# A change to a kernel

A Trainium2 kernel in Tile. Each change is traced through the code before it is run; then its result is given, and at the end why.

## The inputs

From the reference program:

~~~python
D_MODEL = 1024
BATCH = 1
SEQ = 256
DEPTH = 2
GRID_W = 64
CTX_LEN = 256
Q_BLOCK = 128
ROPE_THETA = 10000.0
NORM_EPS = 1e-6
N_MOD = 6
GQA_HEADS = 8
GQA_KV_HEADS = 2
GQA_GROUP = GQA_HEADS // GQA_KV_HEADS
GQA_HEAD_DIM = 64
GQA_WIDTH = GQA_HEADS * GQA_HEAD_DIM
LRU_WIDTH = 512
LRU_BLOCKS = 8
LRU_BLOCK_W = LRU_WIDTH // LRU_BLOCKS
CONV_WIDTH = 4
CONV_PAD = (1, 2)
LRU_C = 8.0
MLA_HEADS = 8
MLA_NOPE = 64
MLA_ROPE = 32
MLA_V = 64
MLA_Q_LORA = 384
MLA_KV_LORA = 256
MLA_WIDTH = MLA_HEADS * MLA_V
N_BRANCHES = 3
IN_WIDTHS = (GQA_WIDTH, GQA_KV_HEADS * GQA_HEAD_DIM, GQA_KV_HEADS * GQA_HEAD_DIM, LRU_WIDTH, LRU_WIDTH,
             MLA_Q_LORA, MLA_KV_LORA, MLA_ROPE, N_BRANCHES * D_MODEL)
IN_WIDTH = sum(IN_WIDTHS)
N_EXPERTS = 16
N_GROUPS = 4
EXPERTS_PER_GROUP = N_EXPERTS // N_GROUPS
TOPK_GROUPS = 1
GROUP_SCORE_TOPK = 2
TOP_K = 2
EXPERT_FF = 512
ROUTED_SCALE = 1.0
kernel_name = 'hybrid_gqa_rglru_mla_moe_prefix'
~~~

The reference program's inputs, by name, type and shape:

~~~text
x: float32 [1, 256, 1024]
c: float32 [1, 1024]
ctx: float32 [1, 256, 1024]
c_ctx: float32 [1024]
w_mod: float32 [2, 1024, 6144]
b_mod: float32 [2, 6144]
norm_mix: float32 [2, 1024]
norm_ffn: float32 [2, 1024]
w_in: float32 [2, 1024, 5536]
gqa_q_norm: float32 [2, 64]
gqa_k_norm: float32 [2, 64]
conv_w: float32 [2, 4, 512]
conv_b: float32 [2, 512]
lru_w_a: float32 [2, 2, 8, 64, 64]
lru_b_a: float32 [2, 2, 512]
lru_w_i: float32 [2, 2, 8, 64, 64]
lru_b_i: float32 [2, 2, 512]
lru_lam: float32 [2, 2, 512]
mla_q_a_norm: float32 [2, 384]
mla_w_qb: float32 [2, 384, 768]
mla_kv_a_norm: float32 [2, 256]
mla_w_kvb: float32 [2, 256, 1024]
w_branch_attn: float32 [2, 512, 1024]
w_branch_lru: float32 [2, 512, 1024]
w_branch_mla: float32 [2, 512, 1024]
w_out: float32 [2, 1024, 1024]
router_w: float32 [1024, 16]
router_bias: float32 [16]
moe_w_gate: float32 [2, 16, 1024, 512]
moe_w_up: float32 [2, 16, 1024, 512]
moe_w_down: float32 [2, 16, 512, 1024]
final_norm: float32 [1024]
~~~

## The kernel

This version passes the check below. Parts that the changes do not touch are left out, as marked.

~~~python
import collections
import itertools
import math
from contextlib import ExitStack
import concourse.bass as bass
import concourse.tile as tile
from concourse import mybir
from concourse.bass import ds
F32 = mybir.dt.float32
F32R = mybir.dt.float32r
BF = mybir.dt.bfloat16
I32 = mybir.dt.int32
AF = mybir.ActivationFunctionType
OP = mybir.AluOpType
AX = mybir.AxisListType
PSUM = bass.MemoryType.PSUM
DRAM = bass.MemoryType.DRAM
D = 1024
KC = D // 128
NL = 2
EPS = 1e-6
NE = 16
# ... lines 23 to 25 left out
WG = 2048
SPLIT = 512
NS = 2
ND = NE - NS
DCAP = (192,) + (128,) * 4 + (64,) * 9
XB = (9, 7)
# ... lines 32 to 37 stand in the diff
XL = 9
XJ = 4
XR = XJ * NE * (XL + 4) + NE
FILL = ((0.5, 0.75, 0.5), (1.0, 1.75, 0.5))
_FIELDS = [
# ... lines 43 to 49 stand in the diff
    _OFF[_n] = (_o, _w)
    _o += _w
NCONST = _o
class Net:
    def __init__(self, tc, ins, out, ctx):
        self.tc, self.nc, self.I, self.out, self.ctx = tc, tc.nc, ins, out, ctx
        e = ctx.enter_context
        self.const = e(tc.tile_pool(name="const", bufs=1))
        self.small = e(tc.tile_pool(name="small", bufs=4))
        self.wp = e(tc.tile_pool(name="wp", bufs=4))
        self.ps = e(tc.tile_pool(name="ps", bufs=1, space=PSUM))
        self.dr = e(tc.tile_pool(name="dr", bufs=1, space=DRAM))
# ... lines 62 to 64 left out
        self.modAB, self.norms = {}, {}
        self.units, self.rate, self.credit = iter(()), 0, 0
        self.ready = collections.deque()
    def c(self, name):
        o, w = _OFF[name]
        return self.cp[:, o:o + w]
    def acc(self):
        return self.ps.tile([128, 512], F32, name="acc", bufs=4)
    def at(self):
        return self.ps.tile([128, 512], F32, name="at", bufs=2)
    def tp(self):
        return self.ps.tile([128, 512], F32, name="tp", bufs=2)
# ... lines 77 to 86 left out
    def copy(self, out, in_):
        self.flip ^= 1
        if self.flip:
            self.nc.scalar.copy(out, in_)
        else:
            self.nc.vector.tensor_copy(out, in_)
    def feed(self, rate, *units):
        self.drain()
        self.units, self.rate, self.credit = itertools.chain(*units), rate, 0.0
# ... lines 96 to 100 left out
    def drain(self):
        for _ in self.units:
            pass
    def mm3(self, acc, ah, al, bh, bl, start, stop):
        nc = self.nc
        nc.tensor.matmul(acc, ah, bh, start=start, stop=False)
        nc.tensor.matmul(acc, ah, bl, start=False, stop=False)
        nc.tensor.matmul(acc, al, bh, start=False, stop=stop)
# ... lines 109 to 118 left out
        h = self.sp.tile([128, SPLIT], F32R, name="wh")[:, :m * n].rearrange("p (m n) -> p m n", m=m)
# ... lines 120 to 126 left out
        for pair in ((2, 3), (0, 1)):
# ... lines 128 to 144 left out
    def proj_tok(self, ws, lh, ll, tiles, evac, first=0, pre=()):
# ... lines 146 to 175 left out
    def setup(self):
# ... lines 177 to 182 left out
        self.tri = const.tile([128, 128], BF, name="trib")
        nc.vector.tensor_copy(self.tri, self.c("tri"))
        self.ones = const.tile([128, 128], BF, name="onesb")
        nc.vector.memset(self.ones, 1.0)
        self.one = self.c("iota")[:, 1:2]
        self.rb = const.tile([128, NE], F32, name="rb")
        nc.vector.tensor_scalar(self.rb, self.c("rbias"), 0.5, None, op0=OP.add)
        self.toki = const.tile([128, 4, 2], BF, name="toki")
        for t in range(4):
            nc.vector.memset(self.toki[:, t, 0:1], 128.0 * t)
            nc.vector.tensor_copy(self.toki[:, t, 1:2], self.c("tok"))
# ... lines 194 to 199 stand in the diff
            x = T.tile([128, 16], F32, name="lx")
            z = T.tile([128, 16], F32, name="lz")
            z2 = T.tile([128, 16], F32, name="lz2")
            s = T.tile([128, 16], F32, name="lser")
            lam = self.c("lam")
            nc.vector.tensor_scalar(s, lam, -1.0, None, op0=OP.mult)
            nc.vector.tensor_tensor(z, lam, s, op=OP.max)
            nc.scalar.activation(x, z, AF.Exp, scale=-1.0)
# ... lines 208 to 222 left out
    def mod_steps(self, l, g):
# ... lines 224 to 226 left out
        ps = self.at() if (l, g) == (0, 1) else self.acc()
# ... lines 228 to 234 left out
        row = bias
# ... lines 236 to 246 left out
        if g:
            X = self.const.tile([128, 2, 8], F32, name=f"mod{l}{g}")
# ... lines 249 to 264 left out
    def mod_row(self, dst, l, g, j0, s):
        t = self.modd[l][g - 1]
        src = bass.AP(tensor=t.tensor, offset=t.offset + (32 * j0 + s) * 512, ap=[[0, 128], [32 * 512, 2], [1, 512]])
        self.nc.gpsimd.dma_start(dst.rearrange("p (j n) -> p j n", j=2), src)
    def norm_r(self, x, junk):
        ss = self.small.tile([128, 1], F32, name="ss")
        self.nc.scalar.activation(junk, x, AF.Square, accum_out=ss)
        return self.rstd(ss, 1, D)
# ... lines 273 to 276 left out
    def first_in(self, hp, hh, hl):
        nc = self.nc
        xT = hp.tile([128, 8, 512], F32, name="xT")
# ... lines 280 to 303 left out
        def mod(c):
            ps = self.tp()
# ... lines 306 to 309 left out
            row = hp.tile([128, 512], F32, name="row", bufs=2)
# ... lines 311 to 321 left out
        def parts(n, w, k, m):
            h = hp.tile([128, m, w.shape[2]], F32R, name=f"{n}h", bufs=2)
            lo = hp.tile([128, m, w.shape[2]], F32R, name=f"{n}l", bufs=2)
            nc.scalar.copy(h, w[:, k:k + m])
            nc.vector.tensor_sub(lo, w[:, k:k + m], h.bitcast(F32))
            return h, lo
# ... lines 328 to 381 left out
        dr = hp.tile([128, 128], F32, name="dr", bufs=2)
# ... lines 383 to 404 left out
        for pr, (ha, hb) in enumerate(pairs):
            pts = {h: pool.tile([128, 4, 256], F32, name="pt", bufs=2) for h in (ha, hb)}
# ... lines 407 to 601 left out
        t1 = T.tile([128, 4, 32], F32, name="rm")
# ... lines 603 to 700 left out
    def branch(self, l, b, o, T, th, m, mh=None, ml=None, ws=None):
# ... lines 702 to 726 left out
    def after_mix(self, l, XP, tiles, mh, ml, x, h2, ws, oh=None):
        nc = self.nc
        nt = len(tiles)
        rt = self.routing_tiles(XP, l, nt)
        rw = self.c("rw").rearrange("p (k e) -> p k e", e=NE)
        with self.pool("am", side="left" if l else "right") as T:
            G = {}
            xT = {1: T.tile([128, 8, 256], F32, name="xT")} if l else {}
            def rows(s):
                g1 = T.tile([128, D], F32, name="g1")
                self.mod_row(g1, l, 1, 0, s)
                for t in (2 * s, 2 * s + 1):
                    nc.scalar.dma_start(x[t], self.xsrc(l, t))
                if l == 0:
                    A2, B2 = (T.tile([128, D], F32, name=n) for n in ("A2", "B2"))
                    self.mod_row(B2, l, 1, 2, s)
                    self.mod_row(A2, l, 2, 0, s)
                At, Bt = self.modAB[l, 2], self.modAB[l, 1]
                wr = T.tile([128, 8, 32], F32, name="wr")
                wb = T.tile([128, 8, NE], F32, name="wb")
                cl = T.tile([128, NE], F32, name="cl", bufs=2)
                full = [128, 8, NE]
                nc.vector.memset(wr, 0.0)
                nc.vector.tensor_mul(wr[:, :, :NE], rw, At[:, s, :, None].to_broadcast(full))
                nc.vector.tensor_mul(wb, rw, Bt[:, s, :, None].to_broadcast(full))
                a = self.at()
                nc.tensor.matmul(a[:, :128], self.one.to_broadcast([128, 128]), wb.rearrange("p k e -> p (k e)"),
                                 start=True, stop=True)
                nc.vector.tensor_reduce(cl, a[:, :128].rearrange("p (k e) -> p e k", e=NE), axis=AX.X, op=OP.add)
                G[s] = (g1, wr, cl) + ((A2, B2) if l == 0 else ())
            ssq = {}
            def proj(s, n):
                cols = slice(n * 512, (n + 1) * 512)
                def put(t, a):
                    y = T.tile([128, 512], F32, name="ytmp", bufs=2)
                    nc.vector.scalar_tensor_tensor(y, a, 0.5, G[s][0][:, cols], op0=OP.mult, op1=OP.mult)
                    nc.vector.tensor_add(x[t][:, cols], x[t][:, cols], y)
                    if n == 0:
                        ssq[t] = self.small.tile([128, 2], F32, name="ssq")
                    nc.scalar.activation(y, x[t][:, cols], AF.Square, accum_out=ssq[t][:, n:n + 1])
                self.proj_tok(ws[n], mh, ml, (2 * s, 2 * s + 1), put, tiles[0])
            def flip(s, n):
                if s not in xT:
                    xT[s] = T.tile([128, 8, 256], F32, name="xT")
# ... lines 771 to 776 left out
            def route(s):
# ... lines 778 to 794 left out
                nc.vector.tensor_reduce(lg, tp[:, :256].rearrange("p (t j e) -> p t e j", t=2, j=4)[:, :, :NE, :],
                                        axis=AX.X, op=OP.add)
# ... lines 797 to 818 left out
            if nt == 4:
# ... lines 820 to 830 left out
                self.ranks(T, rt, 0)
# ... lines 832 to 835 left out
                next(rt["pick"])
                self.ranks(T, rt, 2)
                mark(2)
            else:
                rows(1)
# ... lines 841 to 845 left out
                self.ranks(T, rt, 0)
        return rt
    def routing_tiles(self, pool, l, nt):
        r = {}
        r["r"] = pool.tile([128, nt], F32, name="rr")
        for n, w, dt in (("oh1", NE, F32), ("oh2", NE, F32), ("rk", NE, F32), ("rm", NE, F32), ("asg", NE, BF),
                         ("w1", 1, F32), ("w2", 1, F32)):
            r[n] = pool.tile([128, nt, w], dt, name="r" + n)
# ... lines 854 to 861 stand in the diff
        r["ctl"] = pool.tile([1, 1 + XL], I32, name="rctl")
        return r
    def choose(self, T, rt, lg, i0):
        nc = self.nc
        V = nc.vector
        t2 = slice(i0, i0 + 2)
        def tl(name, *shape):
            return T.tile([128, 2] + list(shape), F32, name="c" + name)
        sc, sel, th = tl("sc", NE), tl("sel", NE), tl("th", NE)
        nc.scalar.activation(th, lg, AF.Tanh, scale=0.5)
        V.scalar_tensor_tensor(sel, th, 0.5, self.rb[:, None, :].to_broadcast([128, 2, NE]), op0=OP.mult, op1=OP.add)
        ps, m1 = T.tile([128, 8, 6], F32, name="cps"), tl("m1", 4)
        s4 = sel.rearrange("p t (g e) -> p (t g) e", g=4)
        V.tensor_add(ps[:, :, 0:3], s4[:, :, 0:3], s4[:, :, 1:4])
        V.tensor_add(ps[:, :, 3:5], s4[:, :, 0:2], s4[:, :, 2:4])
        V.tensor_add(ps[:, :, 5:6], s4[:, :, 0:1], s4[:, :, 3:4])
        V.tensor_reduce(m1.rearrange("p t g -> p (t g)"), ps, axis=AX.X, op=OP.max)
        V.tensor_scalar(sc, th, 0.5, 0.5, op0=OP.mult, op1=OP.add)
        def first_max(src, n):
# ... lines 881 to 883 left out
            V.tensor_reduce(mx, src, axis=AX.X, op=OP.max)
            for i in range(2):
                V.scalar_tensor_tensor(cd[:, i, :n], src[:, i], mx[:, i:i + 1], self.c("adj")[:, NE - n:], op0=OP.is_ge,
                                       op1=OP.mult)
            V.tensor_reduce(fm, cd[:, :, :n], axis=AX.X, op=OP.max)
            return cd, fm
        def put(dst, cd, fm, n, op, f):
            for i in range(2):
                V.tensor_scalar(dst[:, i], cd[:, i, :n], fm[:, i:i + 1], f, op0=op, op1=OP.mult)
# ... lines 893 to 905 left out
        pr, w1, w2, tot = tl("pr", NE), tl("w1", 1), tl("w2", 1), tl("tot", 1)
        V.tensor_mul(pr, o1, sc)
        V.tensor_reduce(w1, pr, axis=AX.X, op=OP.add)
        V.tensor_mul(pr, o2, sc)
        V.tensor_reduce(w2, pr, axis=AX.X, op=OP.add)
        V.tensor_add(tot, w1, w2)
        V.reciprocal(tot, tot)
        V.tensor_mul(rt["w1"][:, t2], w1, tot)
        V.tensor_mul(rt["w2"][:, t2], w2, tot)
        if "idx" not in rt:
            V.tensor_mul(rt["we"], o1, rt["w1"].to_broadcast([128, 2, NE]))
            V.tensor_mul(pr, o2, rt["w2"].to_broadcast([128, 2, NE]))
            V.tensor_add(rt["we"], rt["we"], pr)
    def ranks(self, T, rt, i0):
        nc = self.nc
        V = nc.vector
        ps = self.at()
        for i in (i0, i0 + 1):
            o = ps[:, (i - i0) * NE:(i - i0 + 1) * NE]
            for j in range(i):
                nc.tensor.matmul(o, self.ones, rt["asg"][:, j], start=j == 0, stop=False)
            nc.tensor.matmul(o, self.tri, rt["asg"][:, i], start=i == 0, stop=True)
        t2 = slice(i0, i0 + 2)
        p3 = ps[:, :2 * NE].rearrange("p (t e) -> p t e", e=NE)
        V.scalar_tensor_tensor(rt["rm"][:, t2], p3, 1.0, rt["asg"][:, t2], op0=OP.add, op1=OP.mult)
        V.tensor_copy(rt["rk"][:, t2], p3)
    def tokens(self, oh, out, src):
        for t in range(4):
# ... lines 934 to 950 stand in the diff
            p = slice(i * 128 // n, (i + 1) * 128 // n)
            V.tensor_reduce(ws[p], ps[p, 5 * i + 2:5 * i + 5], axis=AX.X, op=OP.add)
    def extras(self, l, rt, cn, cap, big):
        nc = self.nc
        V = nc.vector
# ... lines 956 to 958 left out
        fg, on, po1, wv = (big[:, o + i * nb:o + (i + 1) * nb] for i in range(4))
# ... lines 960 to 966 left out
        V.tensor_tensor_scan(po1, on, fl1, 0.0, op0=OP.mult, op1=OP.add)
        p2 = big[:, :XL * nb].rearrange("p (i n) -> p i n", i=XL)
        ls = rt["ls"]
        for k in range(2):
            if k == 0:
                V.tensor_mul(wv, fl1, self.c("xe"))
# ... lines 973 to 976 left out
            for i in range(XL):
                V.scalar_tensor_tensor(p2[:, i], po1, float(i + 1), wv, op0=OP.is_equal, op1=OP.mult)
            V.tensor_reduce(ls[:, 1 + XL * k:1 + XL * (k + 1)], p2, axis=AX.X, op=OP.add)
        V.tensor_copy(ls[:, 0:1], po1[:, nb - 1:nb])
        V.tensor_copy(rt["ctl"], ls[0:1, :1 + XL])
    def counts(self, T, rt, nt):
        nc = self.nc
        ct = self.at()
        for i in range(nt):
            nc.tensor.matmul(ct[:, :NE], self.ones, rt["asg"][:, i], start=i == 0, stop=i == nt - 1)
# ... lines 987 to 993 left out
        self.extras(1, rt, cn, cap, big)
    def slots(self, T, P, rt):
        nc = self.nc
        V = nc.vector
        nt = 4
# ... lines 999 to 1010 stand in the diff
            oh = P.tile([128, nt * 128], BF, name="xoh", bufs=2).rearrange("p (t n s) -> p t n s", t=nt, n=n)
            V.tensor_tensor(oh, pl[:, None, None, :128 // n].to_broadcast(f4), src[:, :, :, None].to_broadcast(f4),
                            op=OP.is_equal)
            return oh.rearrange("p t n s -> p t (n s)")
        cn = self.counts(T, rt, nt)
        ps = self.at()[:, :2]
        self.tokens(marked(P, rt["rm"][:, :, 1:2]), ps, self.toki)
        ids = P.tile([128, 1], F32, name="ids")
        V.tensor_reduce(ids, ps, axis=AX.X, op=OP.add)
        V.tensor_copy(rt["idx1"], ids)
        yield
        ky = T.tile([128, NE], F32, name="xky")
        cm = T.tile([128, ND, ND], F32, name="xcm")
        pm = T.tile([128, ND, ND], F32, name="xpm")
        rk = T.tile([128, ND], F32, name="xrk")
        full = [128, ND, ND]
        V.scalar_tensor_tensor(ky, cn, float(NE), self.c("adj"), op0=OP.mult, op1=OP.add)
        kd = ky[:, NS:]
        V.tensor_tensor(cm, kd[:, None, :].to_broadcast(full), kd[:, :, None].to_broadcast(full), op=OP.is_gt)
        V.tensor_reduce(rk, cm, axis=AX.X, op=OP.add)
        V.tensor_tensor(pm, rk[:, :, None].to_broadcast(full), self.c("iota")[:, None, :ND].to_broadcast(full),
                        op=OP.is_equal)
        pt = pm.rearrange("p e q -> p q e")
        V.tensor_tensor(cm, pt, self.c("iota")[:, None, NS:].to_broadcast(full), op=OP.mult)
        V.tensor_reduce(rk, cm, axis=AX.X, op=OP.add)
        V.tensor_copy(rt["perm"], rk[0:1])
        P, big = yield
        rp = T.tile([128, nt, ND], F32, name="xrp")
        r2 = T.tile([128, nt, 2], F32, name="xr2")
        c4 = big[:, :nt * ND * ND].rearrange("p (t a b) -> p t a b", t=nt, a=ND)
        V.tensor_tensor(c4, pt[:, None].to_broadcast([128, nt, ND, ND]),
                        rt["rm"][:, :, None, NS:].to_broadcast([128, nt, ND, ND]), op=OP.mult)
        V.tensor_reduce(rp, c4, axis=AX.X, op=OP.add)
        V.tensor_scalar(r2[:, :, 0:1], rp[:, :, 0:1], -128.0, None, op0=OP.add)
        V.tensor_copy(r2[:, :, 1:2], rp[:, :, 11:12])
        we, pr = rt["we"], P.tile([128, nt, NE], F32, name="spr")
# ... lines 1047 to 1059 stand in the diff
        for bs in LISTED:
            listed(P, bs, ranks)
            P = yield
        T = P
        cap = T.tile([128, NE], F32, name="xcap")
        V.memset(cap[:, :NS], 128.0)
# ... lines 1066 to 1071 stand in the diff
        self.wi += 1
        return p.tile([128, WG], F32, name="w")
    def wload(self, src, k):
# ... lines 1075 to 1083 stand in the diff
        nc = self.nc
        nt = cols[0][0].shape[1]
        oh = T.tile([128, nt, 128], F32, name=name, bufs=1)
        pl = self.c("place")
        for t in range(nt):
            for i, (c, s) in enumerate(cols):
                n = s.stop - s.start
                if wt is None:
# ... lines 1092 to 1095 left out
    def pick(self, h2, oh, bank):
        nc = self.nc
        nt = len(h2)
        for k0 in (0, 4):
            tp = bank()
            for k in range(4):
                for t in range(nt):
                    nc.tensor.matmul(tp[:, k * 128:(k + 1) * 128], h2[t][:, (k0 + k) * 128:(k0 + k + 1) * 128],
                                     oh[:, t], start=t == 0, stop=t == nt - 1)
# ... lines 1105 to 1117 left out
    def full_x(self, T):
# ... lines 1119 to 1121 left out
        def put(k0, t3):
            nc.scalar.copy(xh[:, k0:k0 + 4], t3)
            nc.vector.tensor_sub(xl[:, k0:k0 + 4], t3, xh[:, k0:k0 + 4].bitcast(F32))
        return xh, xl, put
    def full_gather(self, T, T2, idx, *name):
        return self.full_turned(T, self.gather(T2, idx, 128, *name))
    def full_turned(self, T, xg):
        nc = self.nc
        xh, xl, put = self.full_x(T)
# ... lines 1131 to 1136 left out
    def full_in(self, T, x, ws, acc):
        nc = self.nc
        xh, xl = x
        ga, ua = acc(), acc()
        for a, w2 in ((ga, ws[0]), (ua, ws[1])):
            for k in range(8):
                h, lo = self.split(w2[k // 4][:, k % 4:k % 4 + 1])
                self.mm3(a, xh[:, k], xl[:, k], h[:, 0], lo[:, 0], k == 0, k == 7)
                self.fill()
        act = T.tile([128, 512], F32, name="act")
        nc.scalar.activation(act, ga, AF.Silu)
        nc.vector.tensor_mul(act, act, ua)
        return act
    def down(self, T, act, wd, acc):
# ... lines 1151 to 1159 left out
        ya = [acc(), acc()]
# ... lines 1161 to 1165 left out
    def half_gather(self, T, idx):
        nc = self.nc
        xg = self.gather(T, idx, 128)
        xT = T.tile([128, 8, 128], F32, name="xT", bufs=1)
# ... lines 1170 to 1175 left out
    def half_in(self, T, xT, ws, acc, mid=None):
# ... lines 1177 to 1196 left out
    def outputs(self, aT, wd, acc):
        ya = [acc(), acc()]
# ... lines 1199 to 1205 left out
    def places(self, T, cols, wt):
# ... lines 1207 to 1212 left out
        ot = T.tile([128, n, 128], F32R, name="ot", bufs=1)
# ... lines 1214 to 1222 left out
    def weighted(self, yh, yl, ya, w):
        nc = self.nc
        for n in range(2):
            nc.scalar.activation(yh[:, n], ya[n], AF.Copy, scale=w)
            nc.vector.scalar_tensor_tensor(yl[:, n], ya[n], w, yh[:, n].bitcast(F32), op0=OP.mult, op1=OP.subtract)
    def spread(self, ot, tok):
        self.nc.vector.tensor_tensor(ot, self.c("place")[:, None].to_broadcast([128, 4, 128]),
                                     tok[:, :, None].to_broadcast([128, 4, 128]), op=OP.is_equal)
        return ot
    def scatter(self, T, yh, yl, tok, put, ot=None):
        nc = self.nc
        ours = ot is None
        if ours:
            ot = self.spread(T.tile([128, 4, 128], F32R, name="ot", bufs=1), tok)
        for t in (2, 3, 0, 1):
            for n in range(2):
                a = self.at() if ours else self.acc()
                nc.tensor.matmul(a, ot[:, t], yh[:, n], start=True, stop=False)
                nc.tensor.matmul(a, ot[:, t], yl[:, n], start=False, stop=True)
                put(t, n, a)
                yield
    NAMES = ("moeg", "moeu", "moed")
    def expert_loads(self, l, wq):
# ... lines 1246 to 1250 left out
        else:
            order = [(m, e) for e in range(NS) for m in self.NAMES]
        return (self.wload(self.I[m][l, e, h], 2 if m in dn else 4) for m, e in order for h in range(2))
    def early(self, n):
        for _ in range(n):
            self.loaded.append(next(self.granules))
    def loads(self, n):
        return [self.loaded.popleft() if self.loaded else next(self.granules) for _ in range(n)]
# ... lines 1259 to 1261 left out
    def moe0(self, rt, x, h2, hs, wa):
        nc = self.nc
        eng = [mybir.EngineType.SP]
        with ExitStack() as st:
            e = st.enter_context
            w2, T = e(self.pool("w2", N0[1])), e(self.pool("moe", 2))
            self.wq += [w2] * N0[1]
            S = e(self.pool("sl"))
            P = hs.enter_context(self.pool("pk", side="right"))
            slots = self.slots(S, P, rt)
# ... lines 1272 to 1280 stand in the diff
                nc.vector.tensor_mul(z, a, g2[t // 2][:, c])
                (nc.vector if n else nc.gpsimd).tensor_tensor(x[t][:, c], x[t][:, c], z, op=OP.add)
            def put2(t, n, a):
# ... lines 1284 to 1301 stand in the diff
            xh, xl, place = self.full_x(T)
            next(slots)
            for k0, t3 in rt["pick"]:
                place(k0, t3)
            next(slots)
# ... lines 1307 to 1312 stand in the diff
            ya = self.down(T, act, ws[4:], self.acc)
# ... lines 1314 to 1320 stand in the diff
            out()
            ws = self.loads(6)
            act = self.full_in(T, (xh, xl), (ws[:2], ws[2:4]), self.acc)
            out(full(act, ws[4:], 10))
            for _ in range(2):
                slots.send(P)
            pk.close()
            pairs, parts = {}, {}
# ... lines 1329 to 1331 left out
            def half(act, b, i):
                def run():
                    if b not in parts:
                        parts[b] = T2.tile([128, 4, 128], F32, name="aT", bufs=1), []
                    aT, w = parts[b]
                    self.turned(aT, act, i)
                    w.append(i)
                    return self.outputs(aT, [downs[q][0] for q in MADE[b]], self.acc) if len(w) == 2 else None
                return run
            for p in ORDER:
# ... lines 1342 to 1345 left out
                ws = self.expert_at(0, ex, self.NAMES[:2])
                first = p in HALF and HALF[p][0] not in pairs
                if first:
                    ex0 = p, ex
                else:
                    for q, v in ([ex0] if p in HALF else []) + [(p, ex)]:
                        downs[q] = self.expert_at(0, v, self.NAMES[2:])
                new = []
                if p < 5:
                    act = self.full_in(T, self.full_gather(T, T2, rt["idx"][:, p:p + 1]), ws, self.acc)
                    new.append(full(act, downs[p][0], p))
                if p in HALF:
                    b, i = HALF[p]
                    if first:
                        pairs[b] = self.half_gather(T2, rt["idx"][:, b:b + 1])
# ... lines 1361 to 1375 stand in the diff
            fl = self.small.tile([128, 2], F32, name="ssq")
            gate = T.tile([128, 2, 512], F32, name="yh", bufs=1)
            g3 = [g.rearrange("p (n c) -> p n c", n=2) for g in g2]
            nc.vector.tensor_copy(fl[:, 0:1], rt["idx"][:, b:b + 1])
            nc.vector.tensor_scalar(fl[:, 1:2], fl[:, 0:1], 256.0, None, op0=OP.is_ge)
# ... lines 1381 to 1390 stand in the diff
            X = e(self.pool("ex"))
            ctl = rt["ctl"]
            cnt = self.counter(T2)
            self.wi, self.wq = 0, [w2] * N0[1] + [wa] * 5
            n = nc.values_load(ctl[0:1, 0:1], min_val=0, max_val=XB[0])
            with self.tc.For_i(0, n, 1) as i:
                ex = nc.values_load(ctl[0:1, ds(i + 1, 1)], engines=eng, min_val=0, max_val=NE - 1)
                wx = self.expert_at(0, ex)
                rc, wc = self.extra(X, rt, cnt, rt["we"])
                fs = [128, 4, 128]
                oh = X.tile(fs, BF, name="xoh")
                tw = X.tile([128, 4, 5], BF, name="xtw")
                ix, ws, tok = X.tile([128, 1], I32, name="ix"), X.tile([128, 1], F32, name="xw"), X.tile([128, 4], F32, name="xt")
                nc.vector.tensor_tensor(oh, self.c("place")[:, None].to_broadcast(fs), rc.to_broadcast(fs), op=OP.is_equal)
                nc.vector.tensor_copy(tw[..., :2], self.toki)
                self.parts(X, wc.rearrange("p t o -> p (t o)"), tw[..., 2:])
# ... lines 1407 to 1413 stand in the diff
                self.drain()
            self.feed(0, self.scatter(T, *last, None, put2, ot))
            self.drain()
    def counter(self, T):
        cnt = T.tile([128, 1], F32, name="cnt", bufs=1)
        self.nc.vector.memset(cnt, 0.0)
        return cnt
    def extra(self, T, rt, cnt, *weights):
        V = self.nc.vector
        ls = rt["ls"]
        nt = rt["rm"].shape[1]
        V.tensor_scalar(cnt, cnt, 1.0, None, op0=OP.add)
# ... lines 1426 to 1428 left out
        q2 = T.tile([128, nt, NE], F32, name="q2", bufs=1)
        V.tensor_scalar(s1, self.c("xi"), cnt, None, op0=OP.is_equal)
        for k in range(2):
            V.tensor_mul(s2, s1, ls[:, 1 + XL * k:1 + XL * (k + 1)])
            V.tensor_reduce(ev[:, k:k + 1], s2, axis=AX.X, op=OP.add)
        V.tensor_scalar(eo, self.c("iota"), ev[:, 0:1], None, op0=OP.is_equal)
        out = []
        for i, src in enumerate((rt["rm"],) + weights):
# ... lines 1437 to 1441 left out
    def moe1(self, rt, x):
        nc = self.nc
        V = nc.vector
        self.spx.close()
        At, Bt = self.modAB[1, 2], self.modAB[1, 1]
        with ExitStack() as st:
            e = st.enter_context
            w2, T = e(self.pool("w2", NW[2])), e(self.pool("moe", 2))
            self.wq += [w2] * NW[2]
            g2 = T.tile([128, D], F32, name="g2", bufs=1)
            self.mod_row(g2, 1, 2, 2, 1)
            def inputs(cols):
                xT = T.tile([128, 8, 128], F32, name="xT", bufs=1)
                def put(k0, t3):
                    for i in range(4):
                        k = k0 + i
                        a, b = At[:, 1, k:k + 1], Bt[:, 1, k:k + 1]
                        if i % 2:
                            nc.scalar.activation(xT[:, k], t3[:, i], AF.Identity, scale=a, bias=b)
                        else:
                            V.tensor_scalar(xT[:, k], t3[:, i], a, b, op0=OP.mult, op1=OP.add)
# ... lines 1463 to 1466 left out
            def gated(ya, w, m):
                yh, yl = (T.tile([128, 2, 512], F32R, name=f"y{p}", bufs=1) for p in "hl")
                for n in range(2):
                    c = slice(n * 512, (n + 1) * 512)
                    yo = T.tile([128, 512], F32, name="act")
# ... lines 1472 to 1489 left out
            for p in range(NE // 2):
                xT = nxt
# ... lines 1492 to 1494 left out
                self.drain()
                put = self.places(T, columns(p), rt["we"][:, :, 2 * p:2 * p + 2])
                act = self.half_in(T, xT[:, :, 64:], (g[4:6], g[6:]), self.at, lambda: self.turned(aT, act, 0))
                dn = self.loads(4)
                if p == 0:
                    res = [[self.acc(), self.acc()] for _ in x]
# ... lines 1501 to 1505 left out
                else:
                    fn = self.wtile()
# ... lines 1508 to 1515 left out
                ot, w = put
                if p == 0:
                    self.slots1(T, rt, T.tile([128, D], F32, name="yl", bufs=1))
                y = gated(self.outputs(aT, (dn[:2], dn[2:]), self.at), w, 128)
                self.feed(0.25, add(y, ot, 128, p == NE // 2 - 1))
            self.drain()
# ... lines 1522 to 1524 left out
            with self.tc.For_i(0, n, 1) as i:
                ex = nc.values_load(ctl[0:1, ds(i + 1, 1)], engines=[mybir.EngineType.SP], min_val=0, max_val=NE - 1)
                ws = self.expert_at(1, ex)
# ... lines 1528 to 1531 left out
                ot, w = self.places(T, cols, wc)
                self.feed(0, add(gated(self.outputs(aT, [ws[2]], self.at), w, 64), ot, 64, True))
                self.drain()
            for t in range(2):
                y = T.tile([128, D], F32, name=("yh", "yl")[t], bufs=1)
# ... lines 1537 to 1553 left out
    def pool(self, name, bufs=1, **kw):
        return self.tc.tile_pool(name=name, bufs=bufs, reuse_waits="tile", **kw)
    def layer(self, l, first, mix, hh, hl, pre, finish):
        nc = self.nc
        need_ctx = l == 0
        tiles = list(range(4)) if need_ctx else [2, 3]
# ... lines 1560 to 1566 left out
        MM = mg.enter_context(self.pool("mm"))
# ... lines 1568 to 1580 left out
        def pair(pool, b):
            return tuple(pool.tile([128, 4, n], F32R, name=f"o{p}{b}") for p in "hl")
        with self.pool("o0") as O0:
# ... lines 1584 to 1606 left out
            if l == 0:
                self.units = rest[0]
                self.drain()
# ... lines 1610 to 1621 left out
        self.drain()
        right.close()
        if l:
            mh, ml = hh[:, :, n:], hl[:, :, n:]
            XP, w2 = (right.enter_context(self.pool(*a, side="right")) for a in (("xp",), ("w2a", NW[1])))
            self.wq += [w2] * NW[1] + [self.wp] * 4
            wb = [self.load(self.I["wb"][l, 2, i], 16) for i in range(2)]
            ws = [self.wout(l, 0)]
            self.early(4)
        else:
            mh, ml, wb = hh, hl, None
            g2 = [MM.tile([128, 4, n], F32, name=f"o{p}1") for p in "hl"]
            ths[2] = [g2[dt // 4][:, dt % 4] for dt in range(8)]
            XP, w2 = (right.enter_context(self.pool(*a, side="right")) for a in (("xp",), ("w2a", N0[0])))
# ... lines 1636 to 1639 left out
        self.drain()
# ... lines 1641 to 1643 left out
        else:
            ws = [self.wout(l, n) for n in range(2)]
# ... lines 1646 to 1703 left out
def pack(np, i):
# ... lines 1705 to 1708 left out
    fld = {}
# ... lines 1710 to 1713 left out
    def rows(a):
        return np.broadcast_to(np.asarray(a, f32).reshape(1, -1), (128, np.size(a)))
    fld["ident"] = np.eye(128, dtype=f32)
    fld["tri"] = np.triu(np.ones((128, 128), f32), 1)
    fld["cs"] = np.stack([g["c_ctx"].reshape(8, 128), g["c"].reshape(8, 128)], -1).transpose(1, 0, 2).reshape(128, 16)
    fld["gmix"] = chan(g["norm_mix"], (2,))
    fld["convw"] = np.moveaxis(g["conv_w"].reshape(2, 4, 4, 128), 3, 0).transpose(0, 1, 3, 2).reshape(128, 32)
    fld["convb"] = chan(g["conv_b"], (2,))
    fld["ba"], fld["bi"], fld["lam"] = (chan(g[n], (2, 2)) for n in ("lru_b_a", "lru_b_i", "lru_lam"))
    fld["gcq"], fld["gckv"] = chan(g["mla_q_a_norm"], (2,)), chan(g["mla_kv_a_norm"], (2,))
    fld["bm"] = chan(g["b_mod"][0, :2048], ())
    for n, dim in (("g", 64), ("m", 32)):
        cos, sin = _rope(np, dim)
        for nm, t in (("cos", cos), ("sin", sin)):
            fld[nm + n] = t.reshape(2, 128, dim).transpose(1, 0, 2).reshape(128, 2 * dim)
# ... lines 1729 to 1731 left out
    gqk = np.broadcast_to(np.stack([q, swap(q), k, swap(k)], 1).reshape(2, 1, 256), (2, 128, 256))
    rope = np.broadcast_to(np.concatenate([fld.pop("cosg"), fld.pop("sing")], 1)[None], (2, 128, 256))
    out["gpack"] = A(np.concatenate([gqk, rope], 2).astype(f32))
    fld["iota"] = rows(np.arange(16))
    fld["place"] = rows(np.arange(1, 129))
    fld["rbias"] = rows(g["router_bias"])
    fld["fn"] = g["final_norm"].reshape(8, 128).T
    fld["tok"] = np.arange(128)[:, None].astype(f32)
    fld["rw"] = g["router_w"].reshape(8, 128, 16).transpose(1, 0, 2).reshape(128, 128)
# ... lines 1741 to 1746 stand in the diff
    out["x"], out["ctx"] = A(g["x"][0]), A(g["ctx"][0])
    out["nffn"] = A(np.broadcast_to(g["norm_ffn"].reshape(2, 2, 1, 512), (2, 2, 32, 512)).reshape(2, 64, 512))
    w = g["w_mod"].reshape(2, 8, 128, 3, 2048)
    out["wmod"] = A(w.transpose(0, 3, 1, 2, 4))
    w = w[0, :, :, 0].reshape(2, 4, 128, 2, 4, 256)
    out["wmod"][0, 0] = w.transpose(4, 0, 2, 1, 3, 5).reshape(8, 128, 2048)
    b = np.zeros((2, 3, 4, 32, 512), f32)
    b[:, :, :, 0:2] = g["b_mod"].reshape(2, 3, 4, 1, 512)
    out["bmod"] = b.reshape(2, 3, 128, 512)
    cuts = np.cumsum([512, 128, 128, 512, 512, 384, 256, 32])
    zq, zk, zv, zx, zy, zcq, zck, zkr, zg = np.split(g["w_in"], cuts, axis=2)
    def kp(a, h=1):
        l, kk, n = a.shape
        a = A(a.reshape(l, h, kk // 128 // h, 128, n).transpose(0, 1, 3, 2, 4)).reshape(l, h, 128, -1)
        return a if h > 1 else a[:, 0]
    def mkp(a):
        l, kk, n = a.shape
        a = a.reshape(l, kk // 128, 128, n // 256, 2, 128)
        return A(a.transpose(0, 3, 2, 4, 1, 5)).reshape(l, n // 256, 128, -1)
    out["wq"], out["wkv"] = kp(zq, 2), A(kp(np.concatenate([zk, zv], 2)))
    out["wck"], out["wcq"] = kp(np.concatenate([zck, zkr], 2), 2), kp(zcq, 2)
    out["wx"], out["wy"] = mkp(zx), mkp(zy)
# ... lines 1769 to 1795 left out
~~~

## The check

Each version is built for the chip and then run in the instruction-level simulator with its race detector on. The run must end, and the outputs must be finite and agree with the reference within bounds. A version can fail by a data race, a semaphore race, a deadlock, NaN or inf, wrong values, a read of memory that it has not written, or a refusal by the build. The simulator fills memory that was never written with NaN and refuses most reads of bytes that still belong to an earlier tile. Tile gives a tile its slot at its first write; tiles of one tag take their slots in the order in which the code first writes them, while other ready work may be reordered; a deadlock over slots is found when the kernel is built. The race detector takes semaphore waits and drains, with what follows from them, as order. Queue order serves between TensorE's matmuls and transposes, except in the row-tile case below; on another engine it does not order a compute instruction's write after an earlier compute instruction's read, whatever the distance. It also counts as data races, when nothing orders them, two engines on one PSUM bank and 32-partition quadrant, reads included; two matmuls from different row tiles of one tiling mode into one bank and quadrant; and two Pool instructions in which different Q7 cores both read or both write the same 16 partitions, the cores being counted from each operand's start partition. A wait on an engine's compute instruction covers its earlier compute instructions. Most reads of SBUF or PSUM bytes last written under another tensor's name are refused, padding included.

## Change 1, to the kernel above

~~~diff
--- before.py
+++ after.py
@@ -32,6 +32,11 @@
 ORDER = (5, 6, 1, 7, 8, 2, 11, 0, 9, 10, 3, 4, 12, 13)
 MADE = ((0,), (1,), (2,), (3,), (4,), (5, 6), (7, 8), (9, 10), (12, 13), (0, 11), (15,), (14,))
 HALF = {p: (b, i) for b in range(5, 10) for i, p in enumerate(MADE[b])}
+LAST = 8
+ROWS = {0: 0, 9: 128, 1: 256, 2: 384, 3: 512, 4: 640, 5: 768, 6: 896, 7: 1024, 10: 1152, 11: 1280}
+NROW = 1408
+PROW = [ROWS[p] if p < 5 else ROWS[HALF[p][0]] + 64 * HALF[p][1] if HALF[p][0] != LAST else 0 for p in range(ND)]
+PCAP = [0 if HALF.get(p, (0,))[0] == LAST else n for p, n in enumerate(DCAP)]
 LISTED = (11, 10, 5, 1), (6, 2, 9, 0), (7, 3, 4, 8)
 N0 = (5, 3)
 NW = (4, 6, 6)
@@ -43,7 +48,7 @@
     ("ident", 128), ("tri", 128), ("cs", 16), ("gmix", 16), ("convw", 32), ("convb", 8),
     ("ba", 16), ("bi", 16), ("lam", 16), ("gcq", 6), ("gckv", 4), ("bm", 16),
     ("cosm", 64), ("sinm", 64), ("iota", 16), ("place", 128), ("rbias", 16), ("tok", 1), ("rw", 128),
-    ("xe", 64), ("xi", 9), ("fn", 8), ("dcap", 14), ("toff", 4), ("adj", 16),
+    ("xe", 64), ("xi", 9), ("fn", 8), ("dcap", 14), ("toff", 4), ("adj", 16), ("prow", 14), ("pcap", 14),
 ]
 _OFF, _o = {}, 0
 for _n, _w in _FIELDS:
@@ -194,6 +199,7 @@
         self.modd = [[self.dr.tile([128, 512], F32, name=f"modd{l}{g}") for g in range(2)] for l in range(NL)]
         self.xd = self.dr.tile([512, D], F32, name="xd")
         self.h2d = self.dr.tile([512, D], F32, name="h2d")
+        self.yd = self.dr.tile([NROW + 1, D], F32, name="yd")
         self.hp4, self.hn4, self.hba, self.hbi = (const.tile([128, 16], F32, name=n)
                                                   for n in ("hp4", "hn4", "hba", "hbi"))
         with self.pool("setup", side="right") as T:
@@ -854,8 +860,9 @@
         if l == 0:
             r["idx"] = pool.tile([128, 12], I32, name="ridx")
             r["idx1"] = pool.tile([128, 1], I32, name="ridx1")
-            r["tok"] = pool.tile([128, 12, 4], F32, name="rtok")
-            r["ws"] = pool.tile([128, 12], F32, name="rws")
+            r["tok"] = pool.tile([128, 4], F32, name="rtok")
+            r["ws"] = pool.tile([128, 1], F32, name="rws")
+            r["row"] = pool.tile([128, 2, nt], I32, name="rrow")
             r["perm"] = pool.tile([1, ND], I32, name="rperm")
         r["we"] = pool.tile([128, nt, NE], F32, name="rwe")
         r["ls"] = pool.tile([128, 1 + 2 * XL], F32, name="rls")
@@ -934,17 +941,19 @@
             self.nc.tensor.matmul(out, oh[:, t], src[:, t], start=t == 0, stop=t == 3)
     def parts(self, T, w, out):
         V = self.nc.vector
-        f = T.tile(list(w.shape), F32, name="wf")
+        f = T.tile([int(x) for x in w.shape], F32, name="wf")
         V.tensor_copy(out[..., 0], w)
         V.tensor_sub(f, w, out[..., 0])
         V.tensor_copy(out[..., 1], f)
         V.tensor_sub(f, f, out[..., 1])
         V.tensor_copy(out[..., 2], f)
-    def found(self, T, ps, idx, tok, ws):
+    def found(self, T, ps, idx, tok=None, ws=None):
         V = self.nc.vector
         f = T.tile([128, 1], F32, name="fx")
         V.tensor_reduce(f, ps[:, :2], axis=AX.X, op=OP.add)
         V.tensor_copy(idx, f)
+        if tok is None:
+            return
         V.tensor_scalar(tok, self.c("toff"), f, None, op0=OP.add)
         n = ps.shape[1] // 5
         for i in range(n):
@@ -999,12 +1008,11 @@
         pl = self.c("place")
         def listed(P, bs, ranks):
             ps = self.at()
-            outs = [ps[:, 10 * i:10 * i + 5 * len(MADE[b])] for i, b in enumerate(bs)]
+            outs = [ps[:, 10 * i:10 * i + (10 if b == LAST else 2)] for i, b in enumerate(bs)]
             for b, o in zip(bs, outs):
-                ids = MADE[b]
-                self.tokens(marked(P, ranks(b)), o, tw[:, :, ids[0]:ids[-1] + 1:(ids[-1] - ids[0]) or 1])
+                self.tokens(marked(P, ranks(b)), o, tw if b == LAST else self.toki)
             for b, o in zip(bs, outs):
-                self.found(P, o, rt["idx"][:, b:b + 1], rt["tok"][:, b], rt["ws"][:, b:b + 1])
+                self.found(P, o, rt["idx"][:, b:b + 1], *((rt["tok"], rt["ws"]) if b == LAST else ()))
         def marked(P, src):
             n = src.shape[2]
             f4 = [128, nt, n, 128 // n]
@@ -1047,13 +1055,14 @@
         V.tensor_mul(we, rt["oh1"], rt["w1"].to_broadcast([128, nt, NE]))
         V.tensor_mul(pr, rt["oh2"], rt["w2"].to_broadcast([128, nt, NE]))
         V.tensor_add(we, we, pr)
-        V.tensor_tensor(c4, pt[:, None].to_broadcast([128, nt, ND, ND]),
-                        we[:, :, None, NS:].to_broadcast([128, nt, ND, ND]), op=OP.mult)
-        V.tensor_reduce(pr[:, :, :ND], c4, axis=AX.X, op=OP.add)
-        V.tensor_copy(pr[:, :, ND:], we[:, :, :NS])
-        tw = T.tile([128, nt, NE, 5], BF, name="stw")
-        V.tensor_copy(tw[..., :2], self.toki[:, :, None].to_broadcast([128, nt, NE, 2]))
-        self.parts(P, pr, tw[..., 2:])
+        lp = MADE[LAST]
+        c2 = c4[:, :, :2]
+        V.tensor_tensor(c2, pt[:, None, lp[0]:lp[1] + 1].to_broadcast([128, nt, 2, ND]),
+                        we[:, :, None, NS:].to_broadcast([128, nt, 2, ND]), op=OP.mult)
+        V.tensor_reduce(pr[:, :, :2], c2, axis=AX.X, op=OP.add)
+        tw = T.tile([128, nt, 2, 5], BF, name="stw")
+        V.tensor_copy(tw[..., :2], self.toki[:, :, None].to_broadcast([128, nt, 2, 2]))
+        self.parts(P, pr[:, :, :2], tw[..., 2:])
         def ranks(b):
             p = MADE[b][0]
             return r2 if b == 9 else rt["rm"][:, :, p - ND:p - ND + 1] if b > 9 else rp[:, :, p:p + len(MADE[b])]
@@ -1066,6 +1075,25 @@
         V.tensor_mul(cm, pm, self.c("dcap")[:, None, :].to_broadcast(full))
         V.tensor_reduce(cap[:, NS:], cm, axis=AX.X, op=OP.add)
         self.extras(0, rt, cn, cap, T.tile([128, XR], F32, name="xp2"))
+        base, most = (T.tile([128, NE], F32, name=n) for n in ("xrb", "xrc"))
+        for e in range(NS):
+            V.memset(base[:, e:e + 1], float(ROWS[11 - e]))
+        V.memset(most[:, :NS], 128.0)
+        for dst, name in ((base, "prow"), (most, "pcap")):
+            V.tensor_mul(cm, pm, self.c(name)[:, None, :].to_broadcast(full))
+            V.tensor_reduce(dst[:, NS:], cm, axis=AX.X, op=OP.add)
+        V.tensor_scalar(base, base, -1.0 - NROW, None, op0=OP.add)
+        fe = [128, nt, NE]
+        u, ok = (T.tile(fe, F32, name=n) for n in ("xu", "xok"))
+        V.tensor_tensor(u, rt["rm"], base[:, None, :].to_broadcast(fe), op=OP.add)
+        V.tensor_tensor(ok, rt["rm"], most[:, None, :].to_broadcast(fe), op=OP.is_le)
+        V.tensor_mul(u, u, ok)
+        fr = T.tile([128, 2, nt], F32, name="xfr")
+        for i, o in enumerate((rt["oh1"], rt["oh2"])):
+            V.tensor_mul(ok, u, o)
+            V.tensor_reduce(fr[:, i], ok, axis=AX.X, op=OP.add)
+        V.tensor_scalar(fr, fr, float(NROW), None, op0=OP.add)
+        V.tensor_copy(rt["row"], fr)
         yield
     def wtile(self):
         p = self.wq[self.wi % len(self.wq)]
@@ -1075,9 +1103,9 @@
         w = self.wtile()
         self.nc.sync.dma_start(w, src)
         return w.rearrange("p (k n) -> p k n", k=k)
-    def gather(self, T, idx, n, name="xg", bufs=None):
+    def gather(self, T, idx, n, name="xg", bufs=None, src=None):
         xg = T.tile([128, D], F32, name=name, bufs=bufs)
-        self.nc.gpsimd.indirect_dma_start(out=xg[:n], out_offset=None, in_=self.h2d,
+        self.nc.gpsimd.indirect_dma_start(out=xg[:n], out_offset=None, in_=self.h2d if src is None else src,
                                           in_offset=bass.IndirectOffsetOnAxis(ap=idx, axis=0))
         return xg
     def onehot(self, T, cols, name, wt=None):
@@ -1272,9 +1300,6 @@
             todo = []
             def pair(h, l):
                 return tuple(T.tile([128, 2, 512], F32R, name=n, bufs=b) for n, b in (h, l))
-            def put(t, n, a):
-                r = res[t][:, n * 512:(n + 1) * 512]
-                nc.vector.tensor_add(r, r, a)
             def put1(t, n, a):
                 c = slice(n * 512, (n + 1) * 512)
                 z = T.tile([128, 512], F32, name="act")
@@ -1284,18 +1309,16 @@
                 c = x[t][:, n * 512:(n + 1) * 512]
                 nc.vector.tensor_add(c, c, a)
                 if n:
-                    self.norms[t] = self.norm_r(x[t], T2.tile([128, D], F32, name=f"res{t}", bufs=1))
-            def put0(t, n, a):
-                nc.scalar.copy(res[t][:, n * 512:(n + 1) * 512], a)
+                    self.norms[t] = self.norm_r(x[t], T2.tile([128, D], F32, name="yg", bufs=4))
+            staged = itertools.cycle(("yh", "yl"))
             def out(*new):
                 for f, b in todo:
                     ya = f()
                     if b is not None:
-                        self.drain()
-                        y = pair(("yh", 1), ("yl", 1))
-                        self.weighted(*y, ya, rt["ws"][:, b:b + 1])
-                        self.feed(0.65, self.scatter(T, *y, rt["tok"][:, b], put0 if b == 11 else put))
-                        self.credit = -0.5
+                        y = T.tile([128, 2, 512], F32, name=next(staged), bufs=1)
+                        for n in range(2):
+                            nc.scalar.copy(y[:, n], ya[n])
+                        nc.scalar.dma_start(self.yd[ROWS[b]:ROWS[b] + 128], y.rearrange("p n c -> p (n c)"))
                 todo[:] = new
             def full(act, wd, b):
                 return lambda: self.down(T, act, wd, self.acc), b
@@ -1307,6 +1330,9 @@
             for t in (2, 3):
                 nc.gpsimd.dma_start(self.h2d[t * 128:(t + 1) * 128], h2[t])
             xg = self.gather(T, rt["idx1"], 128, "yh", 1)
+            zero = T.tile([128, D], F32, name="yl", bufs=1)
+            nc.vector.memset(zero[0:1], 0.0)
+            nc.gpsimd.dma_start(self.yd[NROW:NROW + 1], zero[0:1])
             ws = self.loads(6)
             act = self.full_in(T, (xh, xl), (ws[:2], ws[2:4]), self.acc)
             xh, xl = self.full_turned(T, xg)
@@ -1314,7 +1340,6 @@
             slots.send((P, T.tile([128, D], F32, name="yl", bufs=1)))
             hs.close()
             T2 = e(self.pool("moe2", 2))
-            res = [T2.tile([128, D], F32, name=f"res{t}", bufs=1) for t in range(4)]
             pk = ExitStack()
             P = pk.enter_context(self.pool("pk2"))
             out((lambda: ya, 11))
@@ -1361,15 +1386,15 @@
                     act = self.half_in(T, pairs[b][:, :, 64 * i:64 * i + 64], ws, self.acc)
                     new.append((half(act, b, i), None if first else b))
                 out(*new)
-            self.drain()
             g2 = [T2.tile([128, D], F32, name="xg") for _ in range(2)]
             for s in range(2):
                 self.mod_row(g2[s], 0, 2, 2, s)
-            for t in range(4):
-                for n in range(2):
-                    c = slice(n * 512, (n + 1) * 512)
-                    nc.vector.tensor_mul(res[t][:, c], res[t][:, c], g2[t // 2][:, c])
-                    nc.gpsimd.tensor_tensor(x[t][:, c], x[t][:, c], res[t][:, c], op=OP.add)
+            for t in (2, 3, 0, 1):
+                ys = [self.gather(T2, rt["row"][:, i, t:t + 1], 128, "yg", 4, self.yd) for i in range(2)]
+                nc.scalar.activation(ys[0], ys[0], AF.Copy, scale=rt["w1"][:, t])
+                nc.vector.scalar_tensor_tensor(ys[0], ys[1], rt["w2"][:, t], ys[0], op0=OP.mult, op1=OP.add)
+                nc.vector.tensor_mul(ys[0], ys[0], g2[t // 2])
+                nc.vector.tensor_add(x[t], x[t], ys[0])
             (f, b), = todo
             last = pair(("xh", 2), ("xl", 2))
             ya = f()
@@ -1381,10 +1406,10 @@
             nc.vector.tensor_scalar(fl[:, 0:1], fl[:, 0:1], 256.0, None, op0=OP.is_lt)
             nc.vector.tensor_scalar(gate, g3[0], fl[:, 0:1], None, op0=OP.mult)
             nc.vector.scalar_tensor_tensor(gate, g3[1], fl[:, 1:2], gate, op0=OP.mult, op1=OP.add)
-            ot = self.spread(T2.tile([128, 8, 128], F32R, name="xT", bufs=1)[:, :4], rt["tok"][:, b])
+            ot = self.spread(T2.tile([128, 8, 128], F32R, name="xT", bufs=1)[:, :4], rt["tok"])
             for n in range(2):
                 yo = T.tile([128, 512], F32, name="act")
-                nc.vector.scalar_tensor_tensor(yo, ya[n], rt["ws"][:, b:b + 1], gate[:, n], op0=OP.mult, op1=OP.mult)
+                nc.vector.scalar_tensor_tensor(yo, ya[n], rt["ws"], gate[:, n], op0=OP.mult, op1=OP.mult)
                 nc.scalar.copy(last[0][:, n], yo)
                 nc.vector.tensor_sub(last[1][:, n], yo, last[0][:, n].bitcast(F32))
             self.load_ahead(*((self.I["wq"][1, i], 4) for i in range(2)), (self.I["wkv"][1], 8))
@@ -1407,7 +1432,7 @@
                 ps = self.at()[:, :5]
                 self.tokens(oh, ps, tw)
                 self.found(X, ps, ix, tok, ws)
-                act = self.full_in(T, self.full_gather(T, T2, ix, "res0", 1), wx, self.acc)
+                act = self.full_in(T, self.full_gather(T, T2, ix), wx, self.acc)
                 y = pair(("yh", 1), ("yl", 1))
                 self.weighted(*y, self.down(T, act, wx[2], self.acc), ws)
                 self.feed(0, self.scatter(T, *y, tok, put1))
@@ -1741,6 +1766,7 @@
     fld["xe"] = rows(np.tile(np.arange(16), XJ))
     fld["xi"] = rows(np.arange(1, XL + 1))
     fld["dcap"] = rows(np.array(DCAP))
+    fld["prow"], fld["pcap"] = rows(np.array(PROW)), rows(np.array(PCAP))
     fld["toff"] = rows(1 - 128 * np.arange(4))
     fld["adj"] = rows(np.arange(1, 17)[::-1])
     out["cpack"] = A(np.concatenate([fld[n].reshape(128, w) for n, w in _FIELDS], 1).astype(f32))
~~~

### Trace

1. Hunks in order.
 - Constants `LAST`, `ROWS`, `NROW=1408`, `PROW`, `PCAP`, with two new `cpack` fields of 14 columns.
 - DRAM tile `yd`, [1409, 1024].
 - `tok` and `ws` shrink to one block; new `row` [128,2,4] I32.
 - `parts` and `found` lose their fixed shapes; `listed` gives only block 8 the ten-column product.
 - `stw` shrinks to two positions; `slots` gains the row computation.
 - `gather` takes `src`.
 - `put` and `put0` go; `put2`'s junk tile becomes tag `yg`, 4 buffers.
 - `out` stages each block through `yh`/`yl` into `yd` by a DMA on the scalar queue.
 - A zero row is written; `res` goes; a gather and combine replaces the gating loop.
 - In the extras loop, `full_gather(T, T2, ix, "res0", 1)` becomes `full_gather(T, T2, ix)`.

2. Constants. HALF holds 5..13 and 0. PROW[0] = 0 because p < 5. PROW[11] = ROWS[9]+64 = 192. PROW[12] and PROW[13] are 0. PCAP is 192, then 128 four times, 64 for 5..11, and 0 for 12 and 13. Position 0 with rank 128..191 lands on rows 128..191, the first half of block 9, which `r2` fills with rank minus 128. Rows 192..255 are position 11. The eleven blocks cover 0..1407 without overlap.

3. Are the row numbers right? `rm` is rank+1 where assigned. With `base` = start − 1 − 1408, `u` is row − 1408. `ok` is `rm <= most`, so a token past its cap gives 0, and adding `float(NROW)` gives 1408, the zero row. Positions 12 and 13 have `most` 0 and rm at least 1, so they also go to the zero row, and block 8 is scattered separately. Experts 0 and 1 take `ROWS[11 - e]`, 1280 and 1152; `ranks(11)` uses column 14−14 = 0, expert 0. These agree, and all values are exact small integers in fp32.

4. Is every `yd` row written before the combine? The first `out((lambda: ya, 11))` only fills `todo`; the next, `out()`, stages block 11. Block 10 follows, then each block in turn. At p = 13, `out(*new)` runs p = 12's entry, whose b is None, and leaves block 8 in `todo`. So eleven DMAs write rows 0..1407, and row 1408 comes from `zero[0:1]`, which is memset. `yd` is a pool tile, so the dependencies between its writers and the gathers are tracked by access. That closes the NaN question.

5. Shapes in `listed`: the matmul for ordinary blocks is `oh[:, t]` by `self.toki[:, t]`, 2 columns into a 2-column slice; for block 8 it is [128,2,5] into 10 columns. `found` with `tok=None` returns after the index. For block 8, n = 10//5 = 2, and each half partition range reads `5*i+2:5*i+5`. These agree. `parts` now gets [128,4,2] into `tw[..., 2:]`, whose first two axes are 4 and 2.

6. `yh`/`yl` with one buffer: `zero` is tag `yl`, then `big` is tag `yl`, then staging alternates `yh`, `yl`. `zero`'s only reader is its DMA. `big` is read in the code of the send that received it (`c4`, then `c2`). Nothing earlier in the tag waits on a later tile. `xg` under tag `yh` is consumed by `full_turned` before the first staged `yh` is written.

7. The combine: each t takes two `yg` tiles of four. `ys[0]` is scaled by ScalarE, then VectorE adds and multiplies. `scale=rt["w1"][:, t]` is [128,1], and every operand is in SBUF. Older `yg` tiles have no reader after their own t, so slots come free.

8. Now tag `xg` in `T2`. `T2 = e(self.pool("moe2", 2))` gives two buffers by default. `gather` builds `T.tile([128, D], F32, name=name, bufs=bufs)`, with name `xg` and bufs None unless told otherwise. After the ORDER loop, `g2 = [T2.tile([128, D], F32, name="xg") for _ in range(2)]`, each written by `mod_row`. Both slots of `xg` then belong to g2[0] and g2[1]. Who reads them last?

9. The gate is formed before the loop from `g3`, views of `g2`, and the new combine reads `g2[t // 2]`; both come before the extras loop. But `put1` holds `nc.vector.tensor_mul(z, a, g2[t // 2][:, c])`, and the extras loop feeds `self.scatter(T, *y, tok, put1)`. `scatter` visits t in (2, 3, 0, 1), so both g2[1] and g2[0] are read inside the loop body. `g2` is a local of `moe0`, closed over by `put1`, and no printed line rebinds it after this pair.

10. Inside the same body, earlier in code, `self.full_gather(T, T2, ix)` calls `self.gather(T2, idx, 128)`, making a third `xg` tile in `T2`. Its first write is the indirect DMA, which needs a slot.
 - One slot is g2[0]'s, released only after all its accessors, `put1`'s multiplies included.
 - Those multiplies read `a`, from matmuls on `yh`/`yl`, from `weighted`, from `down`, from `act`, from `full_in` on the gathered rows.
 - So the gather waits for g2[0]'s release, which waits for `put1`, which waits for the gather.
 The other slot is g2[1]'s, read by the same `put1` for t = 2 and 3, so it is no escape.

11. Could the cycle be avoided by a separate tag? Before the change the loop's gather used tag `res0` with one buffer, whose `res[0]` had its last reader in the removed gating loop. The change removed that name, and no remaining argument selects another tag or a larger `bufs`. Could reordering help? The dependency is data flow through the gathered rows, so no order breaks it. Whether the loop runs zero trips at run time does not matter, since slots are assigned while the kernel is built.

12. Remaining places, briefly. `last` uses `xh`/`xl` with two buffers, and `rt["tok"]` and `rt["ws"]` are written by `found` for block 8. The send that reaches the row computation lies in left-out lines 1342 to 1345; the verdict does not rest on it. New small tiles add about 1.5 KB at most, while four `res` tiles give way to four `yg` tiles of the same size.

13. Weighing. The arithmetic and the staging hold up. The changed gather in the extras loop asks for a third `xg` slot in a two-buffer tag while both holders are still to be read by work that depends on that gather. This is certain on every schedule and is met when the kernel is built, ahead of any numerical result. The forecast is a deadlock over slots.

Verdict before the run: it deadlocks (chance of passing: 4 in 100).

### Result

The version deadlocked.

~~~text
DeadlockException: Deadlock detected!
Tile xg_8355 (needed by I-8358, InstDMACopy from kernel.py::1108) is waiting for a slot of tag 'xg' (without tag= or offset=, a tile's tag is its name) of pool 'moe2' (bufs=2); all of that tag's slots are held by xg_8159, xg_8160.
Tile wh_8405 (needed by I-8407, InstTensorCopy from kernel.py::126) is waiting for a slot of tag 'wh' (without tag= or offset=, a tile's tag is its name) of pool 'split' (bufs=4); all of that tag's slots are held by wh_8377, wh_8384, wh_8391, wh_8398.
If the tiles on a line above must be live at the same time, raise bufs= for their tag or give some of them another tag.
  line 1818, in kernel: with tile.TileContext(nc) as tc:
~~~

## Trying a fix

Step 10 found it: xg_8355, written by I-8358 from `gather`, is the third tile of tag `xg` in `moe2`; xg_8159 and xg_8160 are the `g2` pair. The wh_8405 line likely follows from it. The loop's gather needs a tag whose earlier tiles are finished, such as `yg`.

~~~diff
--- before.py
+++ after.py
@@ -1433,5 +1433,5 @@
                 self.tokens(oh, ps, tw)
                 self.found(X, ps, ix, tok, ws)
-                act = self.full_in(T, self.full_gather(T, T2, ix), wx, self.acc)
+                act = self.full_in(T, self.full_gather(T, T2, ix, "yg", 4), wx, self.acc)
                 y = pair(("yh", 1), ("yl", 1))
                 self.weighted(*y, self.down(T, act, wx[2], self.acc), ws)
~~~

The earlier `yg` tiles are last read by the combine before the loop, and the junk tiles of `put2` come after it, so the gather finds a slot without waiting for `put1`. Tag, size and `bufs=4` match the existing uses, so no space is added. The remaining risk is a second fault, in the row staging, the new small tiles or left-out lines, that the deadlock hid; steps 2 to 7 make that less likely. Chance of passing: 83 in 100.

The patched version passed the check.

The pass confirms that the gather under tag `yg` ends the wait; the patched version was not run on a chip. The patch cures the fault: the gather waits only for combine tiles whose readers stand before the loop. It gives up no part of the change and needs no fifth buffer. The pass covers the staging and row hunks together, each untested alone. The `wh` reading rests partly on left-out lines, as its "likely" says. The gather's tile is not the third of tag `xg` in `moe2`, as the try says: the `ORDER` loop's `full_gather` and `half_gather` calls made tiles of that tag before the `g2` pair. It is the next one after that pair, which holds both slots.

## Why change 1 failed

The rule that decides the case is that the tiles of one tag share its slots, and that a slot comes free after the last access to its tile; it comes from the pool semantics of the language. Before the change the loop's gather had tag `res0`, and the tile that held that slot had its last reader before the loop.

On a chip. The build stops while the instructions are being ordered, so no program exists and nothing reaches a chip.

The trace in hindsight. Steps 8 to 11 decided it, and they hold but for one count: step 10 calls the loop's gather a third `xg` tile, though the `ORDER` loop had made others, already finished with. It is third only when counted from the `g2` pair, and the wait is the same. Step 1 misdescribes one hunk: "`parts` and `found` lose their fixed shapes" is wrong, since `parts` already took `list(w.shape)` and now only casts each entry to `int`, and `found` only makes `tok` and `ws` optional.

Step 12 guesses: "The send that reaches the row computation lies in left-out lines 1342 to 1345". The printed sends stop one short of it, but lines 1329 to 1331 are left out too, so the place is not shown; the verdict did not rest on it.

The recounts hold: eleven blocks of 128 rows give 1408, and position 11 starts at 128 + 64 = 192. The pass of the patched version also supports the row numbers, the zero row and the `yh`/`yl` staging, taken together. The trace did not foresee the `wh` line.

To carry over. When a tile moves to another tag, by a default name or otherwise, list the tiles that already hold that tag's slots and check whether each of them is still to be accessed by work that depends on the new tile.
